# A change to a kernel

A Trainium2 kernel in raw Bass. Each change is traced through the code before it is run; then its result is given, and at the end why.

## The inputs

From the reference program:

~~~python
D_MODEL = 1024
BATCH = 1
SEQ = 512
DEPTH = 1
CONV_W = D_MODEL // 2
N_HEADS = 8
HEAD_DIM = (D_MODEL - CONV_W) // N_HEADS
ATTN_W = N_HEADS * HEAD_DIM
IN_COLS = 3 * CONV_W + 3 * ATTN_W
CONV_K = 3
D_FF = 2816
PLE_DIM = 256
DILATED_PAIRS = ((128, 1), (512, 4), (2048, 16))
BLOCK = 128
EPS = 1e-6
MIX_WIDTH = D_MODEL
A_HEADS = 4
A_DV = MIX_WIDTH // 2 // A_HEADS
A_DK = A_DV // 2
B_HEADS = 4
B_DV = MIX_WIDTH // 2 // B_HEADS
B_DK = B_DV // 2
A_QK = A_HEADS * A_DK
A_V = A_HEADS * A_DV
B_QK = B_HEADS * B_DK
B_V = B_HEADS * B_DV
GLA_RANK = 16
GLA_GATE_TEMP = 16.0
CONV_W_2 = 3
CHUNK = 64
IN_WIDTHS = (2 * A_QK, A_V, A_V, 4 * A_HEADS, B_QK, B_QK, B_V, B_V, 2 * GLA_RANK)
IN_COLS_2 = 2 * A_QK + A_V + A_V + 4 * A_HEADS + B_QK + B_QK + B_V + B_V + 2 * GLA_RANK
_drawn_inputs = setup_inputs
def setup_inputs(seed=0):
    out = dict(first_inputs(seed))
    for name, value in second_inputs(seed + 1).items():
        if name != "x":
            out[name + "_2"] = value
    return out
def setup_inputs(seed=0):
    import zlib
    import numpy as np
    out = dict(_drawn_inputs(seed))
    spreads = {}
    factors = {'conv_b': 7.12,
     'ffn_conv_b': 8.0,
     'g_ple': 6.096,
     'mlstm_conv_b_2': 4.954,
     'mlstm_norm_2': 3.201,
     'gla_b_2': 34.865,
     'ffn_conv_b_2': 6.084,
     'gla_norm_2': 5.644}
    for name, (base, spread) in spreads.items():
        noise = np.random.default_rng([zlib.crc32(name.encode()), seed]).standard_normal(out[name].shape)
        drawn = base * np.exp(spread * noise) if base else spread * noise
        out[name] = __import__('jax').numpy.asarray(drawn.astype(out[name].dtype))
    for name, factor in factors.items():
        out[name] = (out[name] * factor).astype(out[name].dtype)
    return out
~~~

## The kernel

This version passes the check below. Parts that the changes do not touch are left out, as marked.

~~~python
from contextlib import ExitStack
import concourse.bass as bass
from concourse import mybir
F32 = mybir.dt.float32
F32R = mybir.dt.float32r
ALU = mybir.AluOpType
ACT = mybir.ActivationFunctionType
P = 128
T = 512
NT = T // P
D = 1024
DK = D // P
# ... lines 13 to 18 left out
H2 = 4
DV = 128
UW = 8 * P
NS = 6
# ... lines 23 to 35 left out
        at += n
    return at
NPRM = _param_columns()
class Stage:
    def __init__(self, sem, base):
        self.sem = sem
        self.base = base
UNITS = {}
def _unit_table():
# ... lines 45 to 51 stand in the diff
    return at
NU = _unit_table()
DOWN_TILES = (6, 6, 5, 5)
FB = 3
WB = 4
def tokens(j, n=1):
    return slice(j * P, (j + n) * P)
def build(nc, dram, out):
    ctx = ExitStack()
    with ctx:
# ... lines 62 to 70 left out
        KB = 1024
# ... lines 72 to 80 left out
        WL = put("WL", [P, NS, UW], F32R, WL_at)
        WH = put("WH", [P, NS, UW], F32R)
# ... lines 83 to 87 left out
        RS = put("RS", [P, T], F32)
# ... lines 89 to 92 left out
        VA = put("VA", [P, NT, H2, DV + 1], F32)
# ... lines 94 to 116 left out
        GH = put("GH", [P, DK, T], F32R, S_at)
        GL = put("GL", [P, DK, T], F32R, S_at + 16 * KB)
        R = S_at + 32 * KB
# ... lines 120 to 122 left out
        KQT = put("KQT", [P, 2, 2, T], F32, R + 24 * KB)
# ... lines 124 to 132 left out
        NUM = put("NUM", [P, 2 * NT, DV + 1], F32, A_at + 17 * KB)
# ... lines 134 to 138 left out
        PS = ctx.enter_context(nc.psum_tensor("PS", [P, 8, T], F32))
        CUMP = PS[:, 2:4, :]
        pb = [PS[:, i, :] for i in range(8)]
        def sem(name):
            return ctx.enter_context(nc.semaphore(name))
# ... lines 144 to 161 left out
        DIST = ((TMP[:, 2:4, :], AO[:, 0:2, :]), (TMP[:, 2:4, :], KQT[:, 0, :, :]))
# ... lines 163 to 165 left out
        def conv_source(m):
            return pb[CBANK[m]] if m < 2 else TMP[:, m - 2, :]
        def unit_of(m):
            return UNITS["aq"][0] + m if m < 2 else UNITS["ak"][0] + m - 2
# ... lines 170 to 177 left out
        s_used = sem("s_used")
# ... lines 179 to 204 left out
            s_chunk = sem(f"s_ffn_{w}")
            FS["ffn"][w], FS["ffn2"][w] = Stage(s_chunk, 0), Stage(s_chunk, FC)
        s_pin, s_ph, s_pl, s_pgt, s_sg, s_pm, s_ppj, s_pp = (
            sem(f"s_{w}") for w in ("pin", "ph", "pl", "pgt", "sg", "pm", "ppj", "pp"))
        s_gr = sem("s_gr")
        s_gx = sem("s_gx")
        s_gm = sem("s_gm")
        s_kqc, s_xgc = sem("s_kqc"), sem("s_xgc")
        s_brr, s_bsr, s_ym, s_yg = sem("s_brr"), sem("s_bsr"), sem("s_ym"), sem("s_yg")
# ... lines 214 to 220 stand in the diff
        TBANK = (7, 0, 1, 7, 4, 5, 6, 7)
        s_mn = sem("s_mn")
        OWN = 3
        PBANK = (2, 3, 7, 1)
        s_mix, s_mix2, s_bcc = sem("s_mix"), sem("s_mix2"), sem("s_bcc")
        (s_sel, s_row, s_rw8, s_gabs, s_stk, s_stt, s_cols, s_dup, s_msk, s_gpr, s_lax, s_la, s_xg, s_lm) = (
            sem(f"s_{w}") for w in ("sel", "row", "rw8", "gabs", "stk", "stt", "cols", "dup", "msk", "gpr", "lax",
                                      "la", "xg", "lm"))
        s_vb, s_aof, s_dd, s_ee, s_lv, s_gs, s_gb, s_sad, s_sao, s_go, s_oc, s_ybq = (
            sem(f"s_{w}") for w in ("vb", "aof", "dd", "ee", "lv", "gs", "gb", "sad", "sao", "go", "oc", "ybq"))
        s_apad, s_a1, s_a3, s_aqk, s_br, s_va, s_zero = (
            sem(f"s_{w}") for w in ("apad", "a1", "a3", "aqk", "br", "va", "zero"))
# ... lines 233 to 264 left out
        def _(pool):
            def split(u):
# ... lines 267 to 270 left out
                nc.gpsimd.tensor_scalar(WH[:, slot, 0:width], RAW[:, slot, 0:width], 1.0, 1.0, ALU.mult, ALU.mult
                                        ).then_inc(s_hi, 1)
                pool.wait_ge(s_hi, u + 1)
                nc.gpsimd.tensor_tensor(WL[:, slot, 0:width], RAW[:, slot, 0:width],
                                        WH[:, slot, 0:width].bitcast(F32), ALU.subtract).then_inc(s_split, 1)
# ... lines 276 to 285 left out
            for h in range(H2):
                y = YB[:, h, :].rearrange("p (i c) -> p i c", i=NT)
                r = BSS[:, NT * h:NT * h + NT].rearrange("p (i o) -> p i o", o=1).to_broadcast([P, NT, DV])
# ... lines 289 to 295 left out
            def over_rms(n, mix, done, tiles):
                ge(pool, s_rs[n], 1)
                pool.wait_ge(done, DK)
                for m in tiles:
                    nc.gpsimd.tensor_tensor(mix[:, m, :], mix[:, m, :], RS[:], ALU.mult).then_inc(s_mn, 1)
# ... lines 301 to 303 left out
        def _(pe):
            def mm3(o, lh, ll, rh, rl, start, stop):
                nc.tensor.matmul(o, lh, rh, start=start, stop=False)
                nc.tensor.matmul(o, lh, rl, start=False, stop=False)
                return nc.tensor.matmul(o, ll, rh, start=False, stop=stop)
            def ready(u):
                pe.wait_ge(s_split, u + 1)
            def col_tiles(u, slots, tiles, o, hi, lo, each=None, start=True, stop=True):
                s = u % NS
                for n, k in zip(slots, tiles):
                    if each is not None:
                        ge(pe, each, k + 1)
                    c = tokens(n)
                    ins = mm3(o, WH[:, s, c], WL[:, s, c], hi[:, k, :], lo[:, k, :],
                              start and n == slots[0], stop and n == slots[-1])
                return ins
            def col_unit(u, o, hi, lo, each=None):
                return col_tiles(u, range(DK), range(DK), o, hi, lo, each)
            def side_by_side(u0, banks, hi, lo, each, before):
                for n in range(len(banks)):
                    ready(u0 + n)
                for k in range(DK):
                    if k in before:
                        before[k]()
                    ge(pe, each, k + 1)
                    for n, b in enumerate(banks):
                        s = (u0 + n) % NS
                        ins = mm3(pb[b], WH[:, s, tokens(k)], WL[:, s, tokens(k)], hi[:, k, :], lo[:, k, :],
# ... lines 332 to 338 stand in the diff
                for t in range(NT):
# ... lines 340 to 346 stand in the diff
                ge(pe, s_acc[n], DK)
                ins = nc.tensor.matmul(pb[bank], INVD, ACC[:], start=True, stop=True)
                if with_columns:
                    for t in range(NT):
                        ins = nc.tensor.matmul(pb[bank + 1][:, t:t + 1], ACC[:, tokens(t)], INVD[:, 0:1],
                                               start=True, stop=True)
                ins.then_inc(s_ms[n].sem, 1)
            pe.wait_ge(s_cst, 16)
            u0 = UNITS["qk"][0]
# ... lines 356 to 370 left out
            for n in range(4):
# ... lines 372 to 376 left out
                row_unit(u, n, AH, AL).then_inc(s_used, 1)
# ... lines 378 to 380 left out
            def score_step(n):
# ... lines 382 to 388 left out
                nc.tensor.matmul(pb[2 + n % 2][:, 0:w], QT[hp:hp + HD, ht, tokens(i)], KT[hp:hp + HD, ht, 0:w],
                                 start=True, stop=True).then_inc(s_s, 1)
            def turn_step(n):
# ... lines 392 to 397 left out
                for j in range(i + 1):
                    ins = nc.tensor.transpose(pb[4 + n % 2][:, tokens(j)], SC[:, n % 2, tokens(j)], IDENT)
                ins.then_inc(s_pt, 1)
            def value_step(n):
# ... lines 402 to 405 left out
                for j in range(i + 1):
                    ins = nc.tensor.matmul(pb[6 + n % 2][:, 0:HD], PT[:, n % 2, tokens(j)],
                                           V[:, j, h * HD:(h + 1) * HD], start=(j == 0), stop=(j == i))
                ins.then_inc(s_pv, 1)
            for n in range(steps + 2):
                if n < steps:
                    score_step(n)
                    for t in range(3 * n, 3 * n + 3):
# ... lines 414 to 421 left out
                        ins = mm3(pb[cu % 2], WH[:, u % NS, tokens(k)], WL[:, u % NS, tokens(k)],
# ... lines 423 to 432 left out
            def turn_attention():
                pe.wait_ge(s_ptc, steps)
                pe.wait_ge(s_ya, steps)
                for i in range(NT):
                    pe.wait_ge(s_yan, i + 1)
                    for b in range(CK):
                        ins = nc.tensor.transpose(pb[4 + b][:, tokens(i)], YA[:, i, tokens(b)], IDENT)
# ... lines 440 to 447 left out
            def ffn(f, norm, down, free):
                S, u0 = FS[f], UNITS[f][0]
                def chunk(c, each=None):
                    for w, s in enumerate((S["pad"], S["up"])):
# ... lines 452 to 454 left out
                        col_unit(u, pb[2 * (c % FB) + w], AH, AL, each).then_inc(s_used, 1)
                        if each is not None and w == 0:
# ... lines 457 to 467 left out
                def down_tile(m):
                    k0 = 0
                    wait(pe, free, 0, 1, m - 1)
                    for q, nt in enumerate(DOWN_TILES):
# ... lines 472 to 475 left out
                        ins = col_tiles(u, range(nt), range(k0, k0 + nt), pb[4 + m % 2], SH, SL,
                                        start=(q == 0), stop=(q == 3))
                        ins.then_inc(s_used, 1)
                        k0 += nt
# ... lines 480 to 504 left out
            def key_query_unit(name, n, bank):
                u = UNITS[name][0] + n
                ready(u)
                col_unit(u, pb[bank], GH, GL).then_inc(s_used, 1)
# ... lines 509 to 513 left out
            def value_unit(name, n, k, each=None):
                u = UNITS[name][0] + n
                ready(u)
                row_unit(u, k, GH, GL, each=each).then_inc(s_used, 1)
            ge(pe, s_sd["ple"], 1)
            for n in range(2):
                value_unit("bva", n, n, s_gl["mix2"])
            u = UNITS["small"][0]
            ready(u)
            pe.wait_ge(s_pgt, DK)
            col_unit(u, pb[1], GH, GL, s_gl["mix2"]).then_inc(s_used, 1)
            statistic("mix2", True, bank=2)
            key_query_unit("k0", 0, 0)
            value_unit("bvb", 0, 2)
# ... lines 528 to 530 left out
            pe.wait_ge(s_rcd, 2)
            decay_gates(0)
            key_query_unit("q0", 0, 1)
            value_unit("bvc", 0, 3)
            pe.wait_ge(s_vb, NT)
            for n in range(4):
                value_unit("ao", n, n)
            def level_step(n):
                p, j = divmod(n, NT)
# ... lines 540 to 545 stand in the diff
                    kq = level(3 + m) if m < 6 else KQT[:, p, :, :]
                    for u in range(2):
                        c = slice(j * P + u * HD, j * P + (u + 1) * HD)
                        for hh in range(2):
                            r = slice(hh * HD, (hh + 1) * HD)
                            ins = nc.tensor.matmul(PS[u * HD:(u + 1) * HD, hh, m * HD:(m + 1) * HD],
                                                   kq[r, 0, c], kq[r, 1, c], start=True, stop=True)
                ins.then_inc(s_gs, 1)
                if n:
                    pe.wait_ge(s_sao, n)
                for l, c in ((2, tokens(j)), (1, tokens(j ^ 1)), (0, slice(2 * P, T) if j < 2 else slice(0, 2 * P))):
                    kq = level(l)
                    for hh in range(2):
                        r = slice(hh * HD, (hh + 1) * HD)
                        ins = nc.tensor.matmul(PS[:, 2 + hh, c], kq[r, 0, tokens(j)], kq[r, 1, c],
                                               start=True, stop=True)
                ins.then_inc(s_gb, 1)
            def mix_step(n):
# ... lines 564 to 566 left out
                if j == 0:
                    if p:
                        pe.wait_ge(s_va, NT + 1)
                    else:
                        pe.wait_ge(s_aof, NT)
                for hh in range(2):
                    h = 2 * p + hh
                    for i in range(NT):
                        ins = nc.tensor.matmul(PS[:, 6 + hh, tokens(i)], SAB[:, n % 2, hh, tokens(i)],
                                               VB[:, j, h * DV:(h + 1) * DV], start=(i == 0 and j == 0),
                                               stop=(i == NT - 1 and j == NT - 1), skip_group_check=True)
                ins.then_inc(s_go, 1)
            def turn_stack():
# ... lines 580 to 582 left out
                for t in range(NT):
                    ins = nc.tensor.transpose(pb[6][:, tokens(t)], STK[:, tokens(t)], IDENT)
                ins.then_inc(s_stt, 1)
            def stabilisers(h):
                if h == 0:
                    pe.wait_ge(s_zero, 32)
                    pe.wait_ge(s_msk, 2 * NT)
# ... lines 590 to 595 left out
            def half_unit(u, o, half):
# ... lines 597 to 599 left out
                ins = col_tiles(u, ks, ks, o, GH, GL, start=(half == 0), stop=(half == 1))
                if half:
                    ins.then_inc(s_used, 1)
            def level_steps(p, u0):
                for j in range(NT + 1):
                    if j < NT:
                        level_step(NT * p + j)
                    else:
                        pe.wait_ge(s_sao, NT * (p + 1))
                        if p == 0:
                            decay_gates(1)
                        else:
                            stabilisers(0)
                    if j:
                        if j == 1:
                            if p:
                                pe.wait_ge(s_va, NT + 1)
                            else:
# ... lines 618 to 626 stand in the diff
            pe.wait_ge(s_cols, 1)
            key_query_unit("ak", 1, CBANK[3])
            pe.wait_ge(s_a1, 2)
            pe.wait_ge(s_a3, 2)
            pe.wait_ge(s_apad, 4)
# ... lines 632 to 638 stand in the diff
                return PS[:, 4 + n // 3, (n % 3) * (DV + 1):(n % 3 + 1) * (DV + 1)]
            def lstm_scores(n):
                h, j = divmod(n, NT)
                hp, ht = (h % 2) * HD, h // 2
                if n == 0:
                    pe.wait_ge(s_aqk, 4)
                    pe.wait_ge(s_sao, 2 * NT)
                if n >= 2:
                    pe.wait_ge(s_sw, 2 * (n - 1))
                nc.tensor.matmul(pb[2 + n % 2], AK[hp:hp + HD, ht, tokens(j)], AQ[hp:hp + HD, ht, :],
                                 start=True, stop=True).then_inc(s_ms2, 1)
            def lstm_mix(n):
# ... lines 651 to 654 left out
                for d in range(2):
# ... lines 656 to 659 left out
                    for i in tiles:
# ... lines 661 to 664 left out
                        ins = nc.tensor.matmul(state_bank(d, i), WT[:, n % 3, d, tokens(i)], VA[:, j, h, :],
                                               start=first, stop=(j == NT - 1), skip_group_check=True)
                ins.then_inc(s_mo, 1)
            def output_gate(n):
                m, third = divmod(n, 3)
                u = UNITS["br"][0] + 2 + m
                if third == 0:
                    ready(u)
                    pe.wait_ge(s_oc, 2)
                    if m:
                        pe.wait_ge(s_brr, m + 2)
                ks = (range(0, 3), range(3, 6), range(6, 8))[third]
                ins = col_tiles(u, ks, ks, pb[7], GH, GL, start=(third == 0), stop=(third == 2))
                if third == 2:
                    ins.then_inc(s_used, 1)
            def turn_output(n):
                if n < H2:
                    pe.wait_ge(s_ybr, n + 1)
                    pe.wait_ge(s_brr, H2)
                    if n == 1:
                        pe.wait_ge(s_bcc, 2 * H2)
                    if n == 3:
                        pe.wait_ge(s_yg, 1)
                else:
                    pe.wait_ge(s_ym, n - H2 + 1)
                    pe.wait_ge(s_num, 3 * H2)
                    pe.wait_ge(s_yg, H2)
                src = YB[:, n, :] if n < H2 else YM[:, n - H2, :]
                for i in range(NT):
                    ins = nc.tensor.transpose(pb[TBANK[n]][:, tokens(i)], src[:, tokens(i)], IDENT)
                ins.then_inc(s_y2t, 1)
            for n in range(NT * H2 + 1):
                if n < NT * H2:
# ... lines 698 to 711 stand in the diff
            u0 = UNITS["wo2"][0]
            order = (4, 5, 6, 7, 0, 1, 2, 3)
            for n in range(WB):
                ready(u0 + n)
            for q, k in enumerate(order):
                if 3 <= q < 7:
                    turn_output(H2 + q - 3)
                if k >= H2:
                    pe.wait_ge(s_y2p, k - H2 + 1)
                else:
                    pe.wait_ge(s_y2l, k + 1)
                for n in range(WB):
                    s = (u0 + n) % NS
                    ins = mm3(pb[n], WH[:, s, tokens(k)], WL[:, s, tokens(k)], YH[:, k, :], YL[:, k, :],
# ... lines 726 to 737 left out
        def _(act):
# ... lines 739 to 744 left out
            def norm_tile(n, gain, i, per, j, hi, x=None, split=True):
                src = at(X, i, j, per) if x is None else x
                if split:
                    wait(act, s_x[n], i, per, j + 1)
                    A(at(hi, i, j, per), src, ACT.Copy, scale=prm_at(gain, 0, i, per, j)).then_inc(s_gh[n].sem, 1)
                wait(act, s_acc[n], i, per, j - 1)
                A(SQ[:, j % 2, :], src, ACT.Square).then_inc(s_sq[n].sem, 1)
            def norm_root(n, bank=6):
                ge(act, s_ms[n], 1)
                A(RS[:], pb[bank], ACT.Sqrt, bias=EPS_C).then_inc(s_sd[n].sem, 1)
            act.wait_ge(s_prm, 16)
            for k in range(DK):
                if k % 2 == 0:
                    act.wait_ge(s_xin[k // 2], 16)
                A(AH[:, k, :], X[:, k, :], ACT.Copy, scale=prm("g_mix", k)).then_inc(s_gh["mix"].sem, 1)
# ... lines 760 to 782 left out
            for t in range(NT):
                A(V[:, t, :], pb[4 + t], ACT.Copy, scale=RC[:, t:t + 1]).then_inc(s_v, 1)
# ... lines 785 to 805 left out
            for n in range(steps + 1):
# ... lines 807 to 811 left out
                if n >= 1:
# ... lines 813 to 817 left out
                    A(PT[:, m % 2, 0:w], pb[4 + m % 2][:, 0:w], ACT.Copy).then_inc(s_ptc, 1)
# ... lines 819 to 829 left out
            for j in range(CK):
                act.wait_ge(s_yn, j + 1)
                A(YH[:, j, :], SC[:, j % 2, :], ACT.Copy).then_inc(s_ynh, 1)
            act.wait_ge(s_yt, 1)
            act.wait_ge(s_yl, CK)
            for b in range(CK):
                A(YH[:, CK + b, :], pb[4 + b], ACT.Copy, scale=prm("g_oa", b)).then_inc(s_yh, 1)
            def x_tiles(n, gain, hi):
                for m in range(DK):
                    norm_tile(n, gain, m // 2, 2, m % 2, hi)
            x_tiles("ffn", "g_ffn", AH)
            def ffn(f, norm, func, down):
                S = FS[f]
                norm_root(norm)
                def chunk(i, j):
# ... lines 845 to 851 left out
                    A(at(SH, i, j, 2), TMP[:, 2 + j, :], ACT.Copy).then_inc(S["sh"].sem, 1)
# ... lines 853 to 856 left out
                if f == "ffn":
# ... lines 858 to 860 left out
                    for q in range(2):
                        A(PH[:, q, :], PIN[:, q, :], ACT.Copy).then_inc(s_ph, 1)
                def tile(i, j):
                    if f == "ffn":
                        norm_tile("ple", "g_ple", i, 2, j, AH)
                    else:
                        wait(act, s_used, i, 8, u0 + 4 * (j + 1))
                        norm_tile("fpost", None, i, 2, j, None, x=pb[4 + j], split=False)
                        A(at(MIX2, i, j, 2), pb[4 + j], ACT.Copy, scale=prm_at("fpost2", 0, i, 2, j)
# ... lines 870 to 873 left out
            for m in range(DK):
# ... lines 875 to 878 left out
                A(PP[:, m, :], pb[PBANK[m % 4]], ACT.Copy).then_inc(s_pp, 1)
# ... lines 880 to 882 left out
            for m in range(DK + 2):
# ... lines 884 to 886 left out
                if m >= 2:
                    norm_tile("mix2", "pre2", (m - 2) // 2, 2, m % 2, GH)
# ... lines 889 to 911 left out
            gate_log(0)
            A(ROW[2], ROW[2], ACT.Ln, bias=ONE_C[rows]).then_inc(s_rw8, 1)
            def stack_row():
                act.wait_ge(s_gabs, 2)
                A(STK[32:40, :], ROW[1], ACT.Copy).then_inc(s_stk, 1)
            def gate_columns():
                act.wait_ge(s_stt, 1)
                link(A(CG, pb[6].rearrange("p (t g r) -> p t g r", t=NT, g=4)[:, :, :, 0:8], ACT.Copy))
# ... lines 920 to 926 stand in the diff
            sums_copied(0)
            keys_copied(0)
            act.wait_ge(s_rc, 2)
            act.wait_ge(s_used, UNITS["bvc"][0] + 1)
            for t in range(NT):
                A(VB[:, t, :], pb[4 + t], ACT.Copy, scale=RC[:, t:t + 1]).then_inc(s_vb, 1)
            def decay_step(p, l):
                g, b = NL * p + l, (BIG + SMALL)[l]
# ... lines 935 to 946 left out
            def heads_out(p):
                act.wait_ge(s_go, NT * (p + 1))
                act.wait_ge(s_lv, NL * (p + 1))
                A(YB[:, 2 * p:2 * p + 2, :], PS[:, 6:8, :], ACT.Copy).then_inc(s_oc, 1)
            def far_copied(n):
# ... lines 952 to 954 left out
                A(SAB[:, n % 2, :, :], PS[:, 2:4, :], ACT.Copy).then_inc(s_sao, 1)
            def near_copied(n):
# ... lines 957 to 959 left out
                for u in range(2):
                    r = slice(u * HD, (u + 1) * HD)
                    ins = A(SAB[r, n % 2, :, j * P + u * HD:j * P + (u + 1) * HD], near_sums(n)[r], ACT.Copy)
# ... lines 963 to 965 left out
            act.wait_ge(s_used, UNITS["ao"][0] + 4)
# ... lines 967 to 971 left out
                near_copied(n)
                if n == 2:
                    stack_row()
            gate_abs(2)
            gate_abs(3)
            gate_exp(1)
            gate_log(1)
            heads_out(0)
# ... lines 980 to 986 stand in the diff
                    conv_first_tap(m)
                if l == 0:
                    gate_columns()
            for m in range(4):
# ... lines 991 to 997 stand in the diff
                near_copied(n)
            def high_gated(heads):
                for m in heads:
                    act.wait_ge(s_yg, m + 1)
                    A(YH[:, H2 + m, :], BR[:, m, :], ACT.Copy).then_inc(s_y2h, 1)
            def high_turned(heads):
                for m in heads:
                    act.wait_ge(s_y2t, H2 + m + 1)
                    A(YH[:, m, :], pb[TBANK[H2 + m]], ACT.Copy, scale=prm("mnorm", m)).then_inc(s_y2h, 1)
            def stabilisers_copied(h):
# ... lines 1008 to 1013 left out
                for d in range(2):
                    A(STAB[h % 2][:, d, :], pb[d], ACT.Copy).then_inc(s_bcc, 1)
            def scaled_states(h):
                act.wait_ge(s_hb, h + 1)
                for i in range(NT):
                    m = NT + i
                    ins = A(TMP[:, h % 2, tokens(i)], NUM[:, m, 0:DV], ACT.Copy, scale=DN[:, m:m + 1])
# ... lines 1021 to 1023 left out
            for n in range(NT * H2 + 1):
                if n < NT * H2:
# ... lines 1026 to 1028 left out
                    for d in range(2):
# ... lines 1030 to 1034 left out
                        A(WT[:, n % 3, d, tokens(j)], WT[:, n % 3, d, tokens(j)], ACT.Exp).then_inc(s_w, 1)
                    if j == 2 and h < H2 - 1:
                        stabilisers_copied(h + 1)
                if n and n % NT == 0:
                    h = n // NT - 1
                    act.wait_ge(s_mo, n)
                    if h:
                        act.wait_ge(s_hf, h)
                    for b, c in ((0, 3), (1, 3), (2, 2)):
                        A(NUM[:, 3 * b:3 * b + c, :].rearrange("p q c -> p (q c)"),
# ... lines 1045 to 1058 stand in the diff
            high_turned(range(0, H2))
            for m in range(DK):
                act.wait_ge(s_used, UNITS["wo2"][0] + m + 1)
                norm_tile("post", None, m // 2, 2, m % 2, None, x=pb[m % WB], split=False)
                A(MIX[:, m, :], pb[m % WB], ACT.Copy, scale=prm("post2", m)).then_inc(s_mix, 1)
            norm_root("post")
            x_tiles("ffn2", "fpre2", AH)
            ffn("ffn2", "ffn2", ACT.Gelu_apprx_tanh, "down2")
            norm_root("fpost")
        @block.vector
        def _(dve):
# ... lines 1070 to 1075 left out
            def low(n, gain, i, per, j, hi, lo):
                wait(dve, s_gh[n], i, per, j + 1)
                V_.scalar_tensor_tensor(at(lo, i, j, per), at(X, i, j, per), prm_at(gain, 0, i, per, j),
                                        at(hi, i, j, per).bitcast(F32), ALU.mult, ALU.subtract
# ... lines 1080 to 1087 left out
            def norm_reciprocal(n, columns=0):
                ge(dve, s_sd[n], 1)
                V_.reciprocal(RS[:], RS[:]).then_inc(s_rs[n].sem, 1)
# ... lines 1091 to 1107 left out
            for u in range(8):
# ... lines 1109 to 1113 left out
                V_.tensor_tensor(TMP[:, u % 2, :], pb[u % 2], RS[:], ALU.mult).then_inc(s_z, 1)
# ... lines 1115 to 1117 left out
            def conv_c(j):
                dve.wait_ge(s_used, uc + 3 * j + 1)
                V_.tensor_tensor(TMP[:, 0, :], pb[(3 * j) % 2], RS[:], ALU.mult).then_inc(s_cuf, 1)
            def conv_x(j):
                dve.wait_ge(s_used, uc + 3 * j + 2)
                V_.tensor_tensor(TMP[:, 1, :], pb[(3 * j + 1) % 2], RS[:], ALU.mult).then_inc(s_cuf, 1)
                dve.wait_ge(s_cuf, 3 * j + 2)
                V_.tensor_tensor(PAD[:, 0, 2:T + 2], TMP[:, 0, :], TMP[:, 1, :], ALU.mult).then_inc(s_cx, 1)
            def conv_b(j):
# ... lines 1127 to 1133 left out
                V_.tensor_tensor(YC[:, j, :], t, RS[:], ALU.mult).then_inc(s_yc, 1)
# ... lines 1135 to 1199 left out
            def ffn(f, norm, down):
# ... lines 1201 to 1203 left out
                def up(i, j):
                    wait(dve, s_used, i, 4, u0 + 2 * j + 2)
                    wait(dve, S["sl"], i, 2, j - 1)
                    V_.tensor_tensor(TMP[:, 2 + j, :], pb[2 * ((2 * i + j) % FB) + 1], RS[:], ALU.mult).then_inc(S["up"].sem, 1)
                def chunk(i, j):
                    wait(dve, s_used, i, 4, u0 + 2 * j + 1)
                    wait(dve, S["t3"], i, 2, j - 1)
                    V_.tensor_tensor(PAD[:, j, o:o + T], pb[2 * ((2 * i + j) % FB)], RS[:], ALU.mult).then_inc(S["pad"].sem, 1)
# ... lines 1212 to 1251 left out
            def g4(m):
                low("mix2", "pre2", m // 2, 2, m % 2, GH, GL)
                add_square("mix2", m // 2, 2, m % 2)
            dve.wait_ge(s_pp, DK)
            for m in range(DK + 2):
                if m < DK:
# ... lines 1258 to 1260 left out
                    V_.tensor_tensor(TMP[:, m % 2, :], pb[m % 2], RS[:], ALU.mult).then_inc(s_pgt, 1)
# ... lines 1262 to 1272 left out
            dve.wait_ge(s_used, UNITS["small"][0] + 1)
            V_.tensor_tensor(SQ[:, 0, :], pb[1], RS[:], ALU.mult).then_inc(s_row, 1)
# ... lines 1275 to 1281 left out
            def gate_rows(part):
                if part == 0:
                    dve.wait_ge(s_rw8, 1)
                    link(V_.scalar_tensor_tensor(LF, ROW[1], 0.0, ROW[2], ALU.min, ALU.subtract))
                    V_.tensor_tensor_scan(B, LF, LF, 0.0, ALU.add, ALU.min)
                if part == 1:
                    link(V_.tensor_tensor_scan(BRV[:, ::-1], LF[:, ::-1], LF[:, ::-1], 0.0, ALU.add, ALU.min))
                    V_.tensor_tensor(CF, IG, B, ALU.subtract)
                    V_.tensor_tensor(CB, IG, BRV, ALU.subtract).then_inc(s_gabs, 1)
                if part == 2:
                    dve.wait_ge(s_gabs, 2)
                    V_.tensor_tensor_scan(MF, CF, CF, 0.0, ALU.max, ALU.max)
# ... lines 1294 to 1305 stand in the diff
                dve.wait_ge(s_gm, g + 1)
                if p:
                    dve.wait_ge(s_go, NT)
                c, low, log = XG[:, d, :], MINS[p][:, d, :], LOGS[p][:, d, :]
                if d == 0:
                    V_.tensor_tensor_scan(c, low, log, 0.0, ALU.add, ALU.subtract).then_inc(s_xg, 1)
                else:
# ... lines 1313 to 1324 stand in the diff
                if l == 0:
                    dve.wait_ge(s_xgc, p + 1)
                if l >= 2:
                    dve.wait_ge(s_lv, NL * p + l - 1)
                x = XG.rearrange("p d (n w) -> p (d n) w", w=2 * b)
                ref = CUMP.rearrange("p d (n w) -> p (d n) w", w=2 * b)[:, :, b - 1:b].to_broadcast([P, T // b, 2 * b])
                V_.tensor_tensor(DIST[p][l % 2].rearrange("p d (n w) -> p (d n) w", w=2 * b), x, ref,
                                 ALU.subtract).then_inc(s_dd, 1)
            def decayed(p, l):
                b = (BIG + SMALL)[l]
                g = NL * p + l
                dve.wait_ge(s_ee, g + 1)
                if l == 0:
                    dve.wait_ge(s_kqc, p + 1)
                    if p:
                        dve.wait_ge(s_gb, NT)
                d = DIST[p][l % 2]
                own = [list(d.ap[0]), [2 * b, T // (2 * b)], [T + b, 2], [1, b]]
# ... lines 1343 to 1349 stand in the diff
                dve.wait_ge(s_used, unit_of(m) + 1)
                V_.tensor_tensor(conv_source(m), pb[CBANK[m]], RS[:], ALU.mult).then_inc(s_apad, 1)
            def conv_tapped(m):
                dst, x = (AQ if m < 2 else AK)[:, m % 2, :], conv_source(m)
                dve.wait_ge(s_apad, m + 1)
                dve.wait_ge(s_a1, m + 1)
                link(V_.scalar_tensor_tensor(dst[:, 1:T], x[:, 0:T - 1], prm("mcw", m), dst[:, 1:T],
                                             ALU.mult, ALU.add))
                V_.scalar_tensor_tensor(dst[:, 0:T - 1], x[:, 1:T], prm("mcw", 8 + m), dst[:, 0:T - 1],
                                        ALU.mult, ALU.add).then_inc(s_a3, 1)
            masked = TMP[:, 0:2, 0:7 * HD]
            def near_summed(n):
                dve.wait_ge(s_gs, n + 1)
                V_.tensor_tensor(masked, PS[:, 0:2, 0:7 * HD],
                                 LM.rearrange("p (o m) -> p o m", o=1).to_broadcast([P, 2, 7 * HD]), ALU.mult
                                 ).then_inc(s_msk, 1)
                dve.wait_ge(s_msk, n + 1)
# ... lines 1367 to 1371 left out
            def gate_read(m):
                dve.wait_ge(s_used, UNITS["br"][0] + m + 1)
                V_.tensor_tensor(BR[:, m, :], pb[4 + m if m < 2 else 7], RS[:], ALU.mult).then_inc(s_brr, 1)
            distance(0, 0)
            distance(0, 1)
            for l in range(NL):
                decayed(0, l)
                if l + 2 < NL:
                    distance(0, l + 2)
            for n in range(NT):
                near_summed(n)
                if n < NT - 1:
# ... lines 1384 to 1399 stand in the diff
                    distance(1, l + 2)
                for m in scaled.get(l, ()):
                    conv_scaled(m)
                for m in tapped.get(l, ()):
                    conv_tapped(m)
            dve.wait_ge(s_stk, 1)
            V_.memset(VA[:, :, :, DV:DV + 1], 1.0).then_inc(s_va, 1)
            for n in range(NT, 2 * NT):
                near_summed(n)
            dve.wait_ge(s_gb, 2 * NT)
            for m in range(2):
                gate_read(m)
# ... lines 1412 to 1415 left out
            def gated(h):
                y = YM[:, h, :].rearrange("p (i c) -> p i c", i=NT)
                r = MSS[:, NT * h:NT * h + NT].rearrange("p (i o) -> p i o", o=1).to_broadcast([P, NT, DV])
# ... lines 1419 to 1422 left out
            def exponents(n):
# ... lines 1424 to 1428 left out
                for d in range(2):
                    c = CG[:, j, d, h + H2 * d:h + H2 * d + 1]
                    V_.scalar_tensor_tensor(WT[:, n % 3, d, tokens(j)], STAB[h % 2][:, d, tokens(j)], c, NEG[:, d, :],
# ... lines 1432 to 1441 left out
            def state_out(h):
                dve.wait_ge(s_num, 3 * h + 3)
                den = NUM[:, :, DV]
# ... lines 1445 to 1450 left out
            def state_sum(h):
                dve.wait_ge(s_hst, h + 1)
                for i in range(NT):
                    ins = V_.scalar_tensor_tensor(YM[:, h, tokens(i)], NUM[:, i, 0:DV], DN[:, i:i + 1],
                                                  TMP[:, h % 2, tokens(i)], ALU.mult, ALU.add)
                ins.then_inc(s_hf, 1)
                dve.wait_ge(s_hf, h + 1)
                ins = head_squares(YM, h, MSS, TMP[:, h % 2, :])
                if h == H2 - 1:
                    ins.then_inc(s_ybq, 1)
                y = YM[:, h, :].rearrange("p (i c) -> p i c", i=NT)
                V_.tensor_tensor(y, y, AO[:, :, tokens(h)], ALU.mult).then_inc(s_ymo, 1)
            def yb_gated(heads):
                for m in heads:
                    dve.wait_ge(s_y2t, m + 1)
                    dve.wait_ge(s_br, H2)
                    V_.scalar_tensor_tensor(BR[:, m, :], pb[TBANK[m]], prm("gnorm", m), BR[:, m, :],
                                            ALU.mult, ALU.mult).then_inc(s_yg, 1)
            def low_turned(heads):
                for m in heads:
                    dve.wait_ge(s_y2h, H2 + m + 1)
# ... lines 1472 to 1486 stand in the diff
                        dve.wait_ge(s_oc, 2)
                    ins = head_squares(YB, n - 1, BSS, TMP[:, 1, :])
                    if n < H2:
# ... lines 1490 to 1500 stand in the diff
            dve.wait_ge(s_gn, 2)
            link(V_.reciprocal(MSS, MSS))
            gated(0)
            for h in range(H2):
                if h + 1 < H2:
                    gated(h + 1)
                low_turned(range(h, h + 1))
            for m in range(DK):
                add_square("post", m // 2, 2, m % 2)
            norm_reciprocal("post")
            for m in range(DK):
                dve.wait_ge(s_mix, m + 1)
                link(V_.tensor_tensor(MIX[:, m, :], MIX[:, m, :], RS[:], ALU.mult))
# ... lines 1514 to 1522 left out
            for m in range(DK):
                if m < OWN:
                    link(V_.tensor_tensor(MIX2[:, m, :], MIX2[:, m, :], RS[:], ALU.mult))
# ... lines 1526 to 1551 left out
def _column_units(np, w):
    k, c = w.shape
    return w.reshape(k // P, P, c // P, P).transpose(2, 1, 0, 3).reshape(c // P, P, k)
def _row_units(np, w):
    return w.reshape(4, 2, P, T).transpose(0, 2, 1, 3).reshape(4, P, 2 * T)
# ... lines 1557 to 1565 left out
def _layout(np, a):
# ... lines 1567 to 1569 left out
    conv = np.stack([_column_units(np, x) for x in (cc, cx, cb)], axis=1).reshape(12, P, UW)
    gate_up = lambda x, y: np.stack([_column_units(np, x), _column_units(np, y)], axis=1).reshape(2 * FC, P, UW)
    proj = _column_units(np, g("w_ple_proj")).reshape(2, 4, P, 2 * P).transpose(0, 2, 1, 3).reshape(2, P, UW)
    o = np.cumsum([0, 512, 512, 512, 16, 256, 256, 512, 512, 32])
    aqk, av, ao, ag, bq, bk, bv, br, blr = (w2[:, o[i]:o[i + 1]] for i in range(9))
    small = np.zeros((D, P), w2.dtype)
    small[:, 0:4], small[:, 4:8] = ag[:, 0:4], ag[:, 8:12]
    small[:, 32:36], small[:, 36:40] = ag[:, 4:8], ag[:, 12:16]
    small[:, 64:96] = blr
    uaqk = _column_units(np, aqk)
    ubk, ubq, ubv = _column_units(np, bk), _column_units(np, bq), _row_units(np, bv)
# ... lines 1581 to 1588 stand in the diff
        gw[16 * d:16 * d + 16, :, d] = g("gla_w2_2")[d].reshape(16, 2, P)
    prm = np.zeros((P, NPRM), np.float32)
    def put(name, v, rows=slice(0, P)):
        prm[rows, PCOLS[name]:PCOLS[name] + v.shape[1]] = v
    cols = lambda v: v.reshape(-1, P).T
    taps = lambda v: np.concatenate([cols(x) for x in v], axis=1)
    put("eps", np.repeat(np.array([[EPS, HD * EPS, 1.0, 0.0]], np.float32), P, axis=0))
    for name, src in (("g_mix", "g_mix"), ("g_ffn", "g_ffn"), ("g_ple", "g_ple"), ("pre2", "norm_mix_pre_2"),
                      ("post2", "norm_mix_post_2"), ("fpre2", "norm_ffn_pre_2"), ("fpost2", "norm_ffn_post_2"),
# ... lines 1598 to 1601 left out
    for name, src in (("cw", "conv_w"), ("mcw", "mlstm_conv_w_2"), ("fcw", "ffn_conv_w"), ("fcw2", "ffn_conv_w_2")):
        put(name, taps(g(src)))
# ... lines 1604 to 1628 left out
~~~

## The check

Each version is built for the chip and then run in the instruction-level simulator with its race detector on. The run must end, and the outputs must be finite and agree with the reference within bounds. A version can fail by a data race, a semaphore race, a deadlock, NaN or inf, wrong values, a read of memory that it has not written, or a refusal by the build. The simulator fills memory that was never written with NaN and refuses most reads of bytes that still belong to an earlier tile. The race detector takes semaphore waits and drains, with what follows from them, as order. Queue order serves between TensorE's matmuls and transposes, except in the row-tile case below; on another engine it does not order a compute instruction's write after an earlier compute instruction's read, whatever the distance. It also counts as data races, when nothing orders them, two engines on one PSUM bank and 32-partition quadrant, reads included; two matmuls from different row tiles of one tiling mode into one bank and quadrant; and two Pool instructions in which different Q7 cores both read or both write the same 16 partitions, the cores being counted from each operand's start partition. A wait on an engine's compute instruction covers its earlier compute instructions. Most reads of SBUF or PSUM bytes last written under another tensor's name are refused, padding included.

## Change 1, to the kernel above

~~~diff
--- before.py
+++ after.py
@@ -45,7 +45,7 @@
     at = 0
     for name, n in (("qk", 8), ("v", 4), ("conv", 12), ("wo", 8), ("ffn", 2 * FC), ("down", 32),
                     ("pproj", 2), ("pgate", 8),
-                    ("bva", 2), ("small", 1), ("k0", 1), ("bvb", 1), ("q0", 1), ("bvc", 1), ("ao", 4), ("aq", 2), ("kq1", 2), ("ak", 2), ("av", 4), ("br", 4),
+                    ("bva", 2), ("small", 1), ("k0", 1), ("bvb", 1), ("q0", 1), ("bvc", 1), ("ao", 4), ("kq1", 2), ("aq", 2), ("ak", 2), ("av", 4), ("br", 4),
                     ("wo2", 8), ("ffn2", 2 * FC), ("down2", 32)):
         UNITS[name] = (at, n)
         at += n
@@ -214,7 +214,7 @@
         s_ysr = sem("s_ysr")
         s_num = sem("s_num")
         s_nr, s_stkd, s_ymo = sem("s_nr"), sem("s_stkd"), sem("s_ymo")
-        CBANK = (4, 5, 7, 6)
+        CBANK, VBANK, KQ = (0, 1, 7, 6), (0, 1, 6, 7), (0, 4)
         s_ybr = sem("s_ybr")
         s_y2p = sem("s_y2p")
         STAB = (TMP[:, 2:4, :], STB)
@@ -332,7 +332,7 @@
                                   k == 0, k == DK - 1)
                         if k == DK - 1:
                             ins.then_inc(s_used, 1)
-            def row_unit(u, n, hi, lo, banks=4, each=None):
+            def row_unit(u, n, hi, lo, banks=(4, 5, 6, 7), each=None):
                 s = u % NS
                 if each is not None:
                     ge(pe, each, 2 * n + 2)
@@ -340,7 +340,7 @@
                     for kk in range(2):
                         k = 2 * n + kk
                         c = slice(kk * T, (kk + 1) * T)
-                        ins = mm3(pb[banks + t], hi[:, k, tokens(t)], lo[:, k, tokens(t)], WH[:, s, c], WL[:, s, c],
+                        ins = mm3(pb[banks[t]], hi[:, k, tokens(t)], lo[:, k, tokens(t)], WH[:, s, c], WL[:, s, c],
                                   k == 0, k == DK - 1)
                 return ins
             def statistic(n, with_columns=False, bank=6):
@@ -540,6 +540,8 @@
                 if j == 0:
                     pe.wait_ge(s_lv, NL * (p + 1))
                     pe.wait_ge(s_kqc, p + 1)
+                    if p:
+                        pe.wait_ge(s_va, NT + 1)
                 if n:
                     pe.wait_ge(s_msk, n)
                 for m in range(7):
@@ -618,9 +620,10 @@
                                 pe.wait_ge(s_aof, NT)
                         half_unit(u0 + (j - 1) // 2, pb[4 + (j - 1) // 2], (j - 1) % 2)
                         mix_step(NT * p + j - 1)
-            level_steps(0, UNITS["aq"][0])
-            key_query_unit("kq1", 0, 0)
-            key_query_unit("kq1", 1, 1)
+            level_steps(0, UNITS["kq1"][0])
+            pe.wait_ge(s_msk, NT)
+            key_query_unit("aq", 0, CBANK[0])
+            key_query_unit("aq", 1, CBANK[1])
             turn_stack()
             pe.wait_ge(s_oc, 1)
             key_query_unit("ak", 0, CBANK[2])
@@ -632,7 +635,7 @@
             for n in range(4):
                 u = UNITS["av"][0] + n
                 ready(u)
-                row_unit(u, n, GH, GL).then_inc(s_used, 1)
+                row_unit(u, n, GH, GL, VBANK).then_inc(s_used, 1)
             level_steps(1, UNITS["br"][0])
             def state_bank(d, i):
                 n = NT * d + i
@@ -698,14 +701,14 @@
                     lstm_scores(n)
                 if n < 3:
                     output_gate(n)
-                if 4 <= n < 7:
-                    output_gate(n - 1)
+                if 5 <= n < 8:
+                    output_gate(n - 2)
                 if n < 3 * H2 and n % NT == 1:
                     stabilisers(n // NT + 1)
                 if n:
                     lstm_mix(n - 1)
-                if 10 <= n < 14:
-                    turn_output(n - 10)
+                if 11 <= n < 15:
+                    turn_output(n - 11)
             pe.wait_ge(s_sw, 2 * NT * H2)
             pe.wait_ge(s_bcc, 2 * H2)
             pe.wait_ge(s_yg, H2)
@@ -920,7 +923,7 @@
                 A(CG[:, :, 2:4, :], CG[:, :, 2:4, :], ACT.Exp, scale=-1.0).then_inc(s_cols, 1)
             def keys_copied(p):
                 act.wait_ge(s_dup, 2 * (p + 1))
-                A(KQT[:, p, :, :], PS[:, 0:2, :], ACT.Copy).then_inc(s_kqc, 1)
+                A(KQT[:, p, :, :], PS[:, KQ[p]:KQ[p] + 2, :], ACT.Copy).then_inc(s_kqc, 1)
             def sums_copied(p):
                 act.wait_ge(s_xg, 2 * (p + 1))
                 A(CUMP, XG[:], ACT.Copy).then_inc(s_xgc, 1)
@@ -980,7 +983,7 @@
             sums_copied(1)
             conv_first_tap(0)
             keys_copied(1)
-            taps = {0: (1,), 3: (2,), 5: (3,)}
+            taps = {0: (1,), 4: (2,), 6: (3,)}
             for l in range(NL):
                 decay_step(1, l)
                 for m in taps.get(l, ()):
@@ -991,7 +994,7 @@
                 conv_gate(m)
             act.wait_ge(s_used, UNITS["av"][0] + 4)
             for t in range(NT):
-                A(VA[:, t, :, 0:DV], pb[4 + t].rearrange("p (h c) -> p h c", h=H2), ACT.Copy,
+                A(VA[:, t, :, 0:DV], pb[VBANK[t]].rearrange("p (h c) -> p h c", h=H2), ACT.Copy,
                   scale=RC[:, t:t + 1]).then_inc(s_va, 1)
             for n in range(NT, 2 * NT):
                 far_copied(n)
@@ -1045,14 +1048,14 @@
                           PS[:, 4 + b, 0:c * (DV + 1)], ACT.Copy).then_inc(s_num, 1)
                 if n % NT == 2 and n > NT:
                     scaled_states(n // NT - 1)
-                if n == 7:
+                if n == 8:
                     act.wait_ge(s_ybq, 1)
                     A(BSS, BSS, ACT.Sqrt, bias=EPS_C, scale=1.0 / DV).then_inc(s_gn, 1)
                     act.wait_ge(s_brr, H2)
                     for m in range(H2):
                         A(BR[:, m, :], BR[:, m, :], ACT.Silu).then_inc(s_br, 1)
-                if 12 <= n < 16:
-                    high_gated(range(n - 12, n - 11))
+                if 13 <= n < 17:
+                    high_gated(range(n - 13, n - 12))
             scaled_states(H2 - 1)
             act.wait_ge(s_ybq, 2)
             A(MSS, MSS, ACT.Sqrt, bias=EPS_C, scale=1.0 / DV).then_inc(s_gn, 1)
@@ -1294,12 +1297,12 @@
                     link(V_.tensor_tensor_scan(MB[:, ::-1], CB[:, ::-1], CB[:, ::-1], 0.0, ALU.max, ALU.max))
                     V_.tensor_tensor(STK[64:72, :], B, MF, ALU.add)
                     V_.tensor_tensor(STK[96:104, :], BRV, MB, ALU.add).then_inc(s_stkd, 1)
-            def key_projected(name, n):
+            def key_projected(name, n, bank):
                 dve.wait_ge(s_used, UNITS[name][0] + n + 1)
-                V_.tensor_tensor(pb[0], pb[0], RS[:], ALU.mult).then_inc(s_dup, 1)
-            def query_projected(name, n):
+                V_.tensor_tensor(pb[bank], pb[bank], RS[:], ALU.mult).then_inc(s_dup, 1)
+            def query_projected(name, n, bank):
                 dve.wait_ge(s_used, UNITS[name][0] + n + 1)
-                V_.scalar_tensor_tensor(pb[1], pb[1], 0.125, RS[:], ALU.mult, ALU.mult).then_inc(s_dup, 1)
+                V_.scalar_tensor_tensor(pb[bank], pb[bank], 0.125, RS[:], ALU.mult, ALU.mult).then_inc(s_dup, 1)
             def cumulated(g):
                 p, d = divmod(g, 2)
                 dve.wait_ge(s_lax, p + 1)
@@ -1313,12 +1316,12 @@
                     V_.memset(c[:, 0:1], 0.0)
                     V_.tensor_tensor_scan(c[:, 1:T], low[:, 0:T - 1], log[:, 0:T - 1], 0.0,
                                           ALU.add, ALU.subtract).then_inc(s_xg, 1)
-            key_projected("k0", 0)
+            key_projected("k0", 0, KQ[0])
             gate_low(0)
             gate_low(1)
             cumulated(0)
             cumulated(1)
-            query_projected("q0", 0)
+            query_projected("q0", 0, KQ[0] + 1)
             dve.wait_ge(s_lm, 16)
             def distance(p, l):
                 b = (BIG + SMALL)[l]
@@ -1343,7 +1346,7 @@
                 far = [list(d.ap[0]), [2 * b, T // (2 * b)], [b - T, 2], [1, b]]
                 for kq, factor in ((0, bass.AP(d.tensor, d.offset, own)), (1, bass.AP(d.tensor, d.offset + T, far))):
                     ins = V_.tensor_tensor(level(l)[:, kq, :].rearrange("p (n s w) -> p n s w", s=2, w=b),
-                                           pb[kq].rearrange("p (n s w) -> p n s w", s=2, w=b),
+                                           pb[KQ[p] + kq].rearrange("p (n s w) -> p n s w", s=2, w=b),
                                            factor, ALU.mult)
                 ins.then_inc(s_lv, 1)
             def conv_scaled(m):
@@ -1384,16 +1387,16 @@
                     gate_rows(n)
             gate_low(2)
             gate_low(3)
-            conv_scaled(0)
-            conv_scaled(1)
+            key_projected("kq1", 0, KQ[1])
+            query_projected("kq1", 1, KQ[1] + 1)
             cumulated(2)
             cumulated(3)
-            key_projected("kq1", 0)
-            query_projected("kq1", 1)
-            scaled, tapped = {1: (2,), 3: (3,)}, {0: (1,), 4: (2,), 6: (3,)}
+            conv_scaled(0)
+            scaled, tapped = {2: (2,), 4: (3,)}, {1: (1,), 5: (2,), 7: (3,)}
             distance(1, 0)
             distance(1, 1)
             conv_tapped(0)
+            conv_scaled(1)
             for l in range(NL):
                 decayed(1, l)
                 if l + 2 < NL:
@@ -1472,15 +1475,15 @@
                     V_.scalar_tensor_tensor(YL[:, m, :], pb[TBANK[H2 + m]], prm("mnorm", m),
                                             YH[:, m, :].bitcast(F32), ALU.mult, ALU.subtract).then_inc(s_y2l, 1)
             for n in range(NT * H2 + 1):
-                if n in (3, 7):
-                    gate_read(n // 4 + 2)
+                if n in (3, 8):
+                    gate_read(2 if n == 3 else 3)
                 if n < NT * H2:
                     exponents(n)
                 if n:
                     weighted(n - 1)
                     if n % NT == 1 and n > NT:
                         state_out(n // NT - 1)
-                    if n % NT == 3 and n > NT:
+                    if n in (7, 11):
                         state_sum(n // NT - 1)
                 if 1 <= n <= H2:
                     if n == 1:
@@ -1490,11 +1493,12 @@
                         link(ins)
                     else:
                         ins.then_inc(s_ybq, 1)
-                if n == 8:
+                if n == 9:
                     dve.wait_ge(s_gn, 1)
                     V_.reciprocal(BSS, BSS).then_inc(s_bsr, 1)
-                if 11 <= n < 15:
-                    yb_gated(range(n - 11, n - 10))
+                if 12 <= n < 16:
+                    yb_gated(range(n - 12, n - 11))
+            state_sum(H2 - 2)
             state_out(H2 - 1)
             state_sum(H2 - 1)
             V_.memset(PAD[:, 1, 0:1], 0.0)
@@ -1581,8 +1585,8 @@
     w = np.concatenate([
         _column_units(np, wq), _column_units(np, wk), _row_units(np, wv), conv, _column_units(np, g("w_out")),
         gate_up(g("w_gate"), g("w_up")), _down_units(np, g("w_down")), proj, _column_units(np, g("w_ple_gate")),
-        ubv[0:2], _column_units(np, small), ubk[0:1], ubv[2:3], ubq[0:1], ubv[3:4], _row_units(np, ao), uaqk[0:2],
-        ubk[1:2], ubq[1:2], uaqk[2:4], _row_units(np, av), _column_units(np, br), _column_units(np, g("w_out_2")),
+        ubv[0:2], _column_units(np, small), ubk[0:1], ubv[2:3], ubq[0:1], ubv[3:4], _row_units(np, ao), ubk[1:2],
+        ubq[1:2], uaqk[0:2], uaqk[2:4], _row_units(np, av), _column_units(np, br), _column_units(np, g("w_out_2")),
         gate_up(g("ffn_w_gate_2"), g("ffn_w_up_2")), _down_units(np, g("ffn_w_down_2"))], axis=0)
     gw = np.zeros((32, 2, 2, P), w2.dtype)
     for d in range(2):
~~~

### Trace

1. Inventory, in diff order.
- `_unit_table`: kq1 now precedes aq.
- `CBANK` becomes (0,1,7,6). `VBANK` is (0,1,6,7) and `KQ` is (0,4).
- `row_unit`: `banks` becomes a tuple.
- `level_step`: new `s_va` wait for p=1.
- First level pass interleaves kq1 into banks 4,5. Then come an `s_msk` wait and aq into banks 0,1. av goes to `VBANK`.
- PE: output gate thirds 3..5 move to n=5..7, `turn_output` to n=11..14.
- ACT: `keys_copied` reads `KQ[p]`, `taps` are {0,4,6}, VA is read from `VBANK`, the BSS/BR block moves to n=8, `high_gated` to n=13..16.
- DVE: bank arguments, reordered kq1/aq work, new `scaled`/`tapped`, `gate_read(3)` at n=8, reciprocal at n=9, `yb_gated` at n=12..15, `state_sum(2)` after the loop.
- Weights: concatenation reordered.

2. Do unit numbers, data and PE order agree? The table gives ao, kq1(2), aq(2), ak(2), av. The concatenation gives ao, `ubk[1:2]`, `ubq[1:2]`, `uaqk[0:2]`, `uaqk[2:4]`, av. PE issues kq1 in `level_steps(0, UNITS["kq1"][0])`, then aq 0 and 1, ak 0, ak 1. All three agree, so `s_used` counts rise in unit order. The loading and splitting loops are partly left out; the printed `split(u)` goes by index.

3. Banks in the first pass. `level_step` writes 0,1 and 2,3, `half_unit` writes `pb[4 + (j - 1) // 2]`, and `mix_step` writes 6,7. At j=1..2 kq1 unit 0 fills bank 4; at j=3..4 unit 1 fills bank 5. The first write is behind `pe.wait_ge(s_aof, NT)`. That is exactly where `KQ[1]=4` has `key_projected`, `query_projected`, `keys_copied(1)` and `decayed(1,l)` look. The values match: `ubk` is the key (RS only), `ubq` the query (0.125).

4. Does aq into banks 0,1 overwrite near sums still being read? `pe.wait_ge(s_msk, NT)` asks for 4; `near_summed(3)` gives the fourth after its read of `PS[:, 0:2, 0:7 * HD]`. Closed. PE matmuls there precede aq on the same queue.

5. DVE reaches key_projected("kq1",0) after `gate_low(3)`. The wait for unit kq1+1 is met at j=2, kq1+2 at j=4. `cumulated(2)` then waits `s_go` 4, which follows at j=4. None of these PE steps waits on later DVE work in the printed lines. `distance(1,1)` writes `KQT[:,0]`, which `level_step` reads at m=6. Could it now be too early, since kq1 finishes inside the pass? `level_step(3)` is issued before the last `half_unit`, matmuls complete in program order, and `near_summed(3)` has waited `s_gs` 4. Ordered. `decayed(1,0)` waits `s_gb` 4 before rewriting levels.

6. Handshake of ACT and DVE in the second decay pass. ACT runs `sums_copied(1)` (needs `s_xg` 4), `conv_first_tap(0)`, `keys_copied(1)` (needs `s_dup` 4), then the decay steps. DVE runs both projections (`s_dup` 4), both cumulations (`s_xg` 4), `conv_scaled(0)` (`s_apad` 1), distances, `conv_tapped(0)` and `conv_scaled(1)` (`s_apad` 2). The body of `conv_first_tap` is left out; its DVE counterpart uses m+1, and with that count `s_a1` 1 is given before `conv_scaled(1)` is needed.
- l=0: ACT does decay 0, tap 1 (`s_apad` 2 present), `gate_columns`.
- l=1: DVE decays, then `conv_tapped(1)` with `s_a1` 2 already reachable.
- l=2: `conv_scaled(2)` needs ak 0, which needs `s_oc` 1 from `heads_out(0)`, already earlier on ACT.
- l=4: `conv_scaled(3)` needs ak 1, after `s_cols` from ACT l=0. ACT tap 2 at l=4 needs `s_apad` 3, given at DVE l=2.
- l=5, 7: `conv_tapped(2)` and `(3)` use ACT taps at 4 and 6; tap 3 needs `s_apad` 4 from DVE l=4.
NL is 9, since levels 0..2 and `level(3 + m)` for six m are used, so key 7 is reached. No cycle appears.

7. TMP rows 0,1 hold ak sources from l=2 and l=4. `near_summed(4)` rewrites them after `s_gs` 5; PE gives that only after `s_lv` 18, whose last increment is `decayed(1,8)`, later than `conv_tapped(3)` at l=7. The earlier masked reads lie behind the chain to `s_go` 4. Ordered, not only queued.

8. Bank reuse by av. PE waits `s_a1` 2, `s_a3` 2 and `s_apad` 4. The first two end ACT and DVE reads of banks 0,1; the third ends reads of 7 and 6, as m=2,3 read TMP afterwards. So 0,1,6,7 are free while DVE still reads 4,5 in `decayed`. No bank is shared by two engines. VA copies read `pb[VBANK[t]]` after the fourth av unit.

9. Second level pass. Banks 0,1 hold av. The new `pe.wait_ge(s_va, NT + 1)` needs four ACT copies plus the DVE memset; 5 is the total, so increment order is immaterial. Could it deadlock? ACT copies precede `far_copied(4)` and the memset precedes `near_summed(4)`, so neither awaits this step. Banks 4,5 take br units 0,1 after `s_lv` 18 and `s_kqc` 2, so the kq1 readers are done.

10. Output gate and its reader. m=0 fills bank 7 in n=0..2; DVE reads it at n=3 (`s_brr` 3). m=1 starts at PE n=5 behind `s_brr` 3 and ends at n=7. `gate_read(3)` stands at the head of DVE n=8, before `exponents(8)`. PE n=7 needs `lstm_scores(7)`, waiting `s_sw` 12, which `weighted(5)` at DVE n=6 gives; the gate is issued before `lstm_mix(6)`. No cycle.

11. BSS chain. ACT n=8 performs Exp(8), then the NUM copy for h=1 (`s_mo` 8, `s_hf` 1). `state_sum(0)` at DVE n=7 gives the latter. Then `s_ybq` 1 and `s_brr` 4 are ready. DVE n=9 takes `s_gn` 1 after `state_out(1)`. PE n=11 `turn_output(0)` uses `s_ybr`, and DVE n=12 gates it. At PE n=12, bank 0 waits `s_bcc` 8, given at ACT n=10. At PE n=14, bank 7 waits `s_yg` 1 from DVE n=12. ACT n=13..16 takes `s_yg` 1..4 from DVE n=12..15.

12. Does moving `state_sum(2)` past the loop stall? ACT n=16 waits `s_hf` 3 before copying NUM for h=3. DVE n=16 needs only Exp(15) from ACT n=15 and leaves the loop; `state_sum(2)` waits `s_hst` 3 from `scaled_states(2)` at ACT n=14. It then gives `s_hf` 3, ACT copies, and `state_out(3)` sees `s_num` 12. Is the DN rewrite after the DN read merely queued? That `s_num` chain passes through `s_hf` 3, so it is ordered. TMP row 0 is not reused by head 3, which uses row 1.

13. Operands: DVE and ACT on PSUM write fp32, one PSUM tensor each where RS is SBUF; GpSimd gains no PSUM access, which the Trainium skill's PSUM page forbids. All printed `row_unit` callers use the tuple default or `VBANK`.

14. Weighing. No fault is met. The riskiest new access is av and the p=1 near scores in banks 0,1, closed by `s_a1`/`s_a3` and the new `s_va` wait. What remains is the unseen Pool and tap bodies. The forecast is a pass.

Verdict before the run: it passes the check (chance of passing: 84 in 100).

### Result

The version passed the check. It also gave the right result on a Trainium2 chip.

## Why change 1 passed

A near version failed with a data race:

~~~text
PsumBankConflict: PSUM bank conflict (core 0): Activation READ(PS) and the earlier PE WRITE(PS) both use PSUM bank 0, partitions 0-31, and nothing orders them: the earlier instruction is PE instruction #3510 and engine Activation is only synchronized with PE instructions through #3501.
Prior Instruction I-5748 :  PE Matmult out=[dt.float32@PS_set+128:[[4096, 64], [1, 64]]] in=[dt.float32@LVS_96_set+3584:[[7168, 64], [1, 64]], dt.float32@LVS_96_set+3072:[[7168, 64], [1, 64]]] start_tensor_calc=True stop_tensor_calc=True tile_size=(64, 64) tile_position=(0, 0) 
[cut]
~~~

From that version to this one:

~~~diff
--- before.py
+++ after.py
@@ -541,4 +541,6 @@
                     pe.wait_ge(s_lv, NL * (p + 1))
                     pe.wait_ge(s_kqc, p + 1)
+                    if p:
+                        pe.wait_ge(s_va, NT + 1)
                 if n:
                     pe.wait_ge(s_msk, n)
~~~

The tightest new place is banks 0 and 1. With `VBANK` = (0, 1, 6, 7), the av unit ends there. ACT reads it by `A(VA[:, t, :, 0:DV], pb[VBANK[t]]...`, and the next near scores overwrite `PS[u * HD:(u + 1) * HD, hh, ...]` in the same banks.

For p=1 the other waits do not cover those copies. `s_lv` and `s_msk` come from DVE, which waits for none of those copies, and `s_kqc` 2 is given before them. The added `pe.wait_ge(s_va, NT + 1)` asks for 5: four ACT copies and the DVE `memset` of `VA`. It must therefore see all of them.

The near version lacks only that wait and its `if p:`. Its message names a PE matmul at `PS_set+128`, reading `LVS_96_set`, in bank 0, and an Activation read that nothing orders after it. Offset 128 is m=2, u=0, hh=0 of `level_step`. It is the ninth matmul of the step, after eight for m=0 and m=1, and #3510 is nine past #3501. So #3501 fits the last av matmul, which is as far as `act.wait_ge(s_used, UNITS["av"][0] + 4)` takes ACT. The ACT operand is cut, but the ACT read of bank 0 behind that wait is the copy of `VA` for t=0.

Before the change, av lay in banks 4 to 7, which the near and far scores do not write. The `s_va` wait at j=1 was enough. The rule, two engines in one bank and quadrant unordered, stands in the message; the Trainium skill's PSUM page makes a hardware error of two engines there at the same time. No chip run of the near version is shown.

The trace in hindsight. Step 9 decided it: banks 0 and 1 hold av, and the new wait for 5 needs every copy. Recounted and agreeing: `s_lv` 18 for two passes of nine levels, `s_sw` 12 before `lstm_scores(7)`, `s_bcc` 8 by ACT n=10, `s_hf` 3 before the last `NUM` copy.

Step 2 rested partly on left-out loading lines, and step 6 on the left-out body of `conv_first_tap`. The pass settles these for the simulator. The separate right result on the chip agrees.

To carry over. When a change moves an evacuated result into PSUM banks that a later matmul loop writes, check that the loop's first write waits on the evacuating engine's copies. A wait placed later in the loop, for the old banks, does not cover it.
